# A change to a kernel

A Trainium2 kernel in Tile for eight cores. Each change is traced through the code before it is run; then its result is given, and at the end why.

## The inputs

From the reference program:

~~~python
D_MODEL = 2048
BATCH = 1
SEQ = 512
DEPTH = 1
HEAD_DIM = 128
SB_HEADS = 6
SB_WIDTH = SB_HEADS * HEAD_DIM
SC_GROUPS = 4
SC_WIDTH = SC_GROUPS * HEAD_DIM
GDN_HEADS = 6
GDN_WIDTH = GDN_HEADS * HEAD_DIM
D_MIX = SB_WIDTH + SC_WIDTH + GDN_WIDTH
SC_CONV = 3
GDN_CONV = 4
GDN_CHUNK = 64
SB_BLOCK = 128
D_FF = 4 * D_MODEL
RMS_EPS = 1e-6
L2_EPS = 1e-6
IN_DIM = 3 * SB_WIDTH + 3 * SC_WIDTH + 3 * GDN_WIDTH + GDN_WIDTH + 2 * GDN_HEADS
kernel_name = "hybrid_sb_conv_gdn_block"
_drawn_inputs = setup_float32
def setup_float32(seed: int = 0) -> dict:
    key = jax.random.key(0)
    ks = jax.random.split(key, 14)
    f32 = jnp.float32
    x = jax.random.normal(ks[0], (BATCH, SEQ, D_MODEL), f32)
    norm1_w = 1.0 + 0.02 * jax.random.normal(ks[1], (DEPTH, D_MODEL), f32)
    w_in = jax.random.normal(ks[2], (DEPTH, D_MODEL, IN_DIM), f32) * D_MODEL ** -0.5
    sc_conv_w = jax.random.normal(ks[3], (DEPTH, SC_CONV, SC_WIDTH), f32) * SC_CONV ** -0.5
    gdn_conv_w = jax.random.normal(ks[4], (DEPTH, GDN_CONV, 3 * GDN_WIDTH), f32) * GDN_CONV ** -0.5
    gdn_a_log = jnp.log(jax.random.uniform(ks[5], (DEPTH, GDN_HEADS), f32, 1.0, 16.0))
    dt = jnp.exp(jax.random.uniform(ks[6], (DEPTH, GDN_HEADS), f32, np.log(1e-3), np.log(1e-1)))
    gdn_dt_bias = dt + jnp.log(-jnp.expm1(-dt))
    gdn_norm_w = 1.0 + 0.02 * jax.random.normal(ks[7], (DEPTH, HEAD_DIM), f32)
    w_out = jax.random.normal(ks[8], (DEPTH, D_MIX, D_MODEL), f32) * D_MIX ** -0.5
    norm2_w = 1.0 + 0.02 * jax.random.normal(ks[9], (DEPTH, D_MODEL), f32)
    w_up = jax.random.normal(ks[10], (DEPTH, D_MODEL, D_FF), f32) * D_MODEL ** -0.5
    w_down = jax.random.normal(ks[11], (DEPTH, D_FF, D_MODEL), f32) * D_FF ** -0.5
    final_norm_w = 1.0 + 0.02 * jax.random.normal(ks[12], (D_MODEL,), f32)
    return {"x": x, "norm1_w": norm1_w, "w_in": w_in, "sc_conv_w": sc_conv_w,
            "gdn_conv_w": gdn_conv_w, "gdn_a_log": gdn_a_log, "gdn_dt_bias": gdn_dt_bias,
            "gdn_norm_w": gdn_norm_w, "w_out": w_out, "norm2_w": norm2_w, "w_up": w_up,
            "w_down": w_down, "final_norm_w": final_norm_w}
def setup_float32(seed=0):
    import zlib
    import numpy as np
    out = dict(_drawn_inputs(seed))
    spreads = {}
    factors = {'norm1_w': 2.745,
     'gdn_a_log': 3.216,
     'gdn_norm_w': 30.075,
     'norm2_w': 11.215,
     'final_norm_w': 8.488}
    for name, (base, spread) in spreads.items():
        noise = np.random.default_rng([zlib.crc32(name.encode()), seed]).standard_normal(out[name].shape)
        drawn = base * np.exp(spread * noise) if base else spread * noise
        out[name] = __import__('jax').numpy.asarray(drawn.astype(out[name].dtype))
    for name, factor in factors.items():
        out[name] = (out[name] * factor).astype(out[name].dtype)
    return out
def setup_inputs():
    return {k: jnp.asarray(v).astype(jnp.bfloat16) for k, v in setup_float32(0).items()}
~~~

## The kernel

This version passes the check below.

~~~python
import contextlib
import numpy as np
import ml_dtypes
from concourse import mybir
import concourse.bass as bass
BF = mybir.dt.bfloat16
F32 = mybir.dt.float32
U16 = mybir.dt.uint16
ALU = mybir.AluOpType
ACT = mybir.ActivationFunctionType
GROUPS = [list(range(8))]
def input_shard_spec():
    ax = ("core_a", "core_b", "hbm")
    return {
        "w_out": (None, None, ax),
        "w_up": (None, None, ax),
        "w_down": (None, ax, None),
    }
def _consts():
    i = np.arange(128)
    r, c = i[:, None], i[None, :]
    mats = {}
    mats["ident"] = (r == c)
    mats["triu"] = (r <= c)
    mats["sgt"] = (r > c)
    for s in (1, 2, 4, 8, 16, 32, 64):
        m = ((r // s) % 2 == 0) & (c // s == r // s + 1)
        mats["lv%d" % s] = m | (r == c)
    mats["ntri"] = -1.0 * (r >= c)
    mats["mneg"] = np.where(r >= c, -30000.0, 0.0)
    mats["blk8"] = (r // 8 == c // 8)
    mats["sel8"] = (r == c % 8)
    names = list(mats)
    arr = np.concatenate([np.asarray(mats[n], np.float32) for n in names], axis=1)
    return names, arr.astype(ml_dtypes.bfloat16)
def kernel(tc, ins, outs):
    E = mybir.EngineType
    with (
        tc.sbuf_pool(name="sb", bufs=1) as sb,
        tc.psum_pool(name="ps", bufs=8) as pp,
    ):
        with tc.manual_schedule(engines={E.PE, E.Pool, E.SP}):
            with contextlib.ExitStack() as order:
                rest = _mixer(tc, ins, outs, sb, pp, order)
            with tc.manual_schedule(engines={E.Activation, E.DVE}):
                rest()
def _mixer(tc, ins, outs, sb, pp, order):
    nc = tc.nc
    E = mybir.EngineType
    order.enter_context(tc.manual_schedule(engines={E.Activation, E.DVE}))
    why = "pid is in range(8), so the value is in range for every core"
    def within(v, lo, hi):
        return nc.s_assert_within(v, lo, hi, skip_runtime_bounds_check_because=why)
    x = ins["x"]
    w_in = ins["w_in"]
    out = outs[0]
    nc.scalar.preload_act_table_set("natural_log_exp_and_others")
    def psum(name, dt=F32):
        n = 512 if dt == F32 else 1024
        return pp.tile([128, n], dt, name=name, tag="ps")
    def bcast(dst, srct, **kw):
        with tc.collective(replica_groups=GROUPS, shared_outs=[dst], sems=1) as cc:
            inc = cc.remote_dma_broadcast_einops(dst, srct, remote_sem=cc.sems[0], **kw)
            cc.wait_inc(cc.sems[0], inc, acquire=[dst])
    def bcast2(parts):
        with tc.collective(replica_groups=GROUPS, shared_outs=[p[0] for p in parts], sems=len(parts)) as cc:
            inc = [cc.remote_dma_broadcast_einops(p[0], p[1], remote_sem=cc.sems[i], **p[2]) for i, p in enumerate(parts)]
            for i, p in enumerate(parts):
                cc.wait_inc(cc.sems[i], inc[i], acquire=[p[0]])
    names, arr = _consts()
    cdram = nc.inline_tensor(arr, name="cmats")
    nconst = len(names)
    cview = cdram[:, :].rearrange("p (n c) -> p n c", c=128)
    cm = sb.tile([128, nconst, 128], BF, name="cm")
    C = {n: cm[:, k, :] for k, n in enumerate(names)}
    ident = C["ident"]
    nc.sync.dma_start(out=cm[:, 0:3, :], in_=cview[:, 0:3, :])
    prow1 = sb.tile([16, 128], BF, name="prow1")
    xp = []
    for j in range(4):
        if j % 2 == 0:
            xt_ = sb.tile([128, 2, 4, 512], BF, name="x%d" % j, tag="A%d" % (j // 2))
        xp.append(xt_[:, j % 2])
    def load_x(j):
        nc.sync.dma_start(out=xp[j], in_=x[0, :, 512 * j:512 * j + 512].rearrange("(b p) c -> p b c", p=128))
    load_x(0)
    nc.sync.dma_start(out=prow1[:], in_=ins["norm1_w"][0, :].rearrange("(k p) -> k p", p=128))
    pid = nc.partition_id()
    isB = within(pid // 6, 0, 1)
    hh = within(pid - isB * 2, 0, 5)
    sg = within(pid % 2, 0, 1)
    offA = [3840, 4608, 5376, 6144, 0, 768]
    offB = [3328, 2816, 3072, 2560, 3584, 2304]
    wtok = sb.tile([128, 16, 130], BF, name="wtok", tag="wtok")
    wab = sb.tile([128, 16, 12], BF, name="wab")
    wt = [None] * 6
    for t in (1, 0, 2, 4, 3, 5):
        if t in (1, 2, 3):
            wpair = sb.tile([128, 2, 16, 128], BF, name="wp%d" % t, tag="wp%d" % (t - 1))
        wt[t] = wpair[:, 0 if t in (1, 2, 3) else 1]
    def woff(t):
        return within(hh * 128 + offA[t] + isB * (offB[t] - 512 - offA[t]), 0, 6796)
    def load_w(dst, off, j, n=4):
        nc.sync.dma_start(out=dst[:, n * j:n * j + n, 0:128], in_=w_in[0, 128 * n * j:128 * n * (j + 1), bass.ds(off, 128)].rearrange("(k p) c -> p k c", p=128))
    tokoff = within(hh * 128 + 1536, 0, 6796)
    off1 = woff(1)
    load_w(wt[1], off1, 0)
    load_x(1)
    load_w(wtok, tokoff, 0)
    nc.sync.dma_start(out=wab[:], in_=w_in[0, :, 6912:6924].rearrange("(k p) c -> p k c", p=128))
    load_w(wt[1], off1, 1)
    load_x(2)
    load_w(wtok, tokoff, 1)
    load_w(wt[1], off1, 2)
    load_x(3)
    load_w(wtok, tokoff, 2)
    load_w(wt[1], off1, 3)
    load_w(wtok, tokoff, 3)
    for t in (0, 2, 4, 5, 3):
        off = woff(t)
        for j in range(2):
            load_w(wt[t], off, j, 8)
        if t == 0:
            nc.sync.dma_start(out=cm[:, 3:nconst, :], in_=cview[:, 3:nconst, :])
    xo = sb.tile([128, 4, 256], BF, name="xo")
    nc.sync.dma_start(out=xo[:], in_=x[0, :, bass.ds(pid * 256, 256)].rearrange("(b p) c -> p b c", p=128))
    wout = sb.tile([128, 16, 256], BF, name="wout", tag="wout")
    nc.sync.dma_start(out=wout[:], in_=ins["w_out"][0].rearrange("(k p) c -> p k c", p=128))
    fw8 = sb.tile([8, 256], BF, name="fw8")
    nc.sync.dma_start(out=fw8[:], in_=ins["final_norm_w"][:].rearrange("(c e) -> c e", e=256))
    wup = sb.tile([128, 16, 1024], BF, name="wup")
    for q in range(4):
        nc.sync.dma_start(out=wup[:, :, 256 * q:256 * q + 256], in_=ins["w_up"][0, :, 256 * q:256 * q + 256].rearrange("(k p) c -> p k c", p=128))
    hTt = [sb.tile([128, 8, 512], BF, name="hT%d" % u, tag="A%d" % (2 + u)) for u in range(2)]
    def hT(k):
        return hTt[k // 8][:, k % 8, :]
    NR = 12 + 6 + 1 + 2
    prow = sb.tile([NR, 128], BF, name="prow")
    gcw = ins["gdn_conv_w"]
    abp = sb.tile([128, 2], BF, name="abp")
    for t in (1, 0, 2):
        nc.gpsimd.dma_start(out=prow[4 * t:4 * t + 4, :], in_=gcw[0, :, bass.ds(hh * 128 + t * 768, 128)])
    nc.gpsimd.dma_start(out=abp[:, 0:1], in_=ins["gdn_a_log"][0:1, bass.ds(hh, 1)].to_broadcast((128, 1)))
    nc.gpsimd.dma_start(out=abp[:, 1:2], in_=ins["gdn_dt_bias"][0:1, bass.ds(hh, 1)].to_broadcast((128, 1)))
    for t in range(2):
        nc.gpsimd.dma_start(out=prow[12 + 3 * t:15 + 3 * t, :], in_=ins["sc_conv_w"][0, :, bass.ds(sg * 128 + t * 256, 128)])
    nc.gpsimd.dma_start(out=prow[18:19, :], in_=ins["gdn_norm_w"][:, :])
    nc.gpsimd.dma_start(out=prow[19:21, :], in_=ins["norm2_w"][0, bass.ds(pid * 256, 256)].rearrange("(k p) -> k p", p=128))
    def const_tile(shape, v, name, dt=F32, eng=nc.vector):
        t = sb.tile(shape, dt, name=name)
        eng.memset(t[:], v)
        return t
    e6 = const_tile([128, 1], 1e-6, "e6")
    e10 = const_tile([128, 1], 1.28e-10, "e10")
    one = const_tile([128, 1], 1.0, "one")
    ones = const_tile([128, 128], 1.0, "ones", BF)
    nones = const_tile([128, 128], -1.0, "nones", BF)
    meanm = const_tile([128, 128], 2.0 ** -7, "meanm", BF)
    wz = sb.tile([128, 512], BF, name="wz", tag="h3")
    nc.vector.memset(wz[:], 0.0)
    c13 = const_tile([128, 128], 2.0 ** -13, "c13", BF)
    predi = sb.tile([128, 1], F32, name="predi")
    pm = sb.tile([128, 256], U16, name="pm")
    iot = sb.tile([128, 8], F32, name="iot")
    nc.vector.memset(iot[:, 0:6], 0.0)
    nc.vector.memset(iot[:, 6:8], 1.0)
    nc.vector.tensor_copy(predi[:], iot[:, bass.ds(pid, 1)])
    nc.vector.tensor_copy(pm[:], predi[:].to_broadcast((128, 256)))
    ut = {}
    for t in range(3):
        ut[t] = sb.tile([128, 515], BF, name="u%d" % t)
        nc.vector.memset(ut[t][:, 0:3], 0.0)
    warm = psum("warm")
    for _ in range(4):
        nc.tensor.matmul(warm[:], ones[:], wz[:], start=True, stop=True)
    p1p = psum("p1p", BF)
    nc.tensor.transpose(p1p[:, 0:16], prow1[:], ident[0:16, 0:16])
    pc1 = sb.tile([128, 16], F32, name="pc1")
    nc.vector.tensor_copy(pc1[:], p1p[:, 0:16])
    st = sb.tile([128, 4, 4], F32, name="st")
    tps = []
    kps = []
    def stats(j, blocks):
        for tb in blocks:
            jq = sb.tile([128, 512], BF, name="jq", tag="f%d" % tb)
            if tb < 2:
                nc.scalar.activation(jq[:], xp[j][:, tb, :], ACT.Square, accum_out=st[:, tb, j:j + 1])
            else:
                nc.vector.scalar_tensor_tensor(jq[:], xp[j][:, tb, :], 1.0, xp[j][:, tb, :], ALU.mult, ALU.mult, accum_out=st[:, tb, j:j + 1])
    rsum = sb.tile([128, 4], F32, name="rsum")
    r1 = sb.tile([128, 4], F32, name="r1")
    def xpose(j):
        stats(j, (0, 1, 2, 3))
        for g in range(2):
            xtp = psum("xtp", BF)
            for kk in range(2):
                for tb in range(4):
                    nc.tensor.transpose(xtp[:, kk * 512 + tb * 128:kk * 512 + tb * 128 + 128], xp[j][:, tb, (2 * g + kk) * 128:(2 * g + kk + 1) * 128], ident)
            if g == 1 and j == 3:
                nc.vector.tensor_reduce(rsum[:], st[:], mybir.AxisListType.X, ALU.add)
            for kk in range(2):
                k = 4 * j + 2 * g + kk
                if g == 0:
                    nc.vector.tensor_scalar(hT(k), xtp[:, kk * 512:(kk + 1) * 512], pc1[:, k:k + 1], None, ALU.mult)
                else:
                    nc.scalar.activation(hT(k), xtp[:, kk * 512:(kk + 1) * 512], ACT.Copy, scale=pc1[:, k:k + 1])
                if k == 14:
                    nc.scalar.activation(r1[:], rsum[:], ACT.Ln, bias=e6[:], scale=1.0 / 2048)
                    nc.scalar.activation(r1[:], r1[:], ACT.Exp, scale=-0.5)
        if j == 1:
            for i in range(2):
                nc.vector.tensor_copy(wtok[:, :, 128 + i:129 + i], wab[:, :, bass.ds(hh + 6 * i, 1)])
    def key(j):
        if j == 0:
            kps.append(psum("kps"))
        for k in range(4 * j, 4 * j + 4):
            nc.tensor.matmul(kps[0][:], wt[1][:, k, :], hT(k), start=(k == 0), stop=(k == 15))
    def tok(j, a=0, b=4):
        if j == 0:
            tps.extend(psum("tps%d" % tb) for tb in range(4))
        for k in range(4 * j + a, 4 * j + b):
            for tb in range(4):
                nc.tensor.matmul(tps[tb][:, 0:130], hT(k)[:, tb * 128:(tb + 1) * 128], wtok[:, k, :], start=(k == 0), stop=(k == 15))
    xpose(0)
    key(0)
    xpose(1)
    tok(0)
    key(1)
    xpose(2)
    tok(1)
    key(2)
    xpose(3)
    pcolp = psum("pcolp", BF)
    nc.tensor.transpose(pcolp[:, 0:NR], prow[:], ident[0:NR, 0:NR])
    pcol = sb.tile([128, NR], F32, name="pcol")
    nc.vector.tensor_copy(pcol[:], pcolp[:, 0:NR])
    diag = sb.tile([128, 8, 128], BF, name="diag")
    for k in (4, 5, 6, 7, 8, 9, 10, 11):
        eng = nc.vector if 4 <= k < 8 else nc.gpsimd
        eng.tensor_scalar(diag[:, k - 4, :], ident, pcol[:, k:k + 1], 1.0, ALU.mult, ALU.mult)
    rhl = sb.tile([128, 2, 4], BF, name="rhl")
    nc.vector.tensor_copy(rhl[:, 0, :], r1[:])
    nc.vector.tensor_tensor(rhl[:, 1, :], r1[:], rhl[:, 0, :], ALU.subtract)
    rlo = sb.tile([128, 2], F32, name="rlo")
    nc.vector.tensor_tensor(rlo[:], r1[:, 2:4], rhl[:, 0, 2:4], ALU.subtract)
    rdg = []
    for u in range(2):
        rd = sb.tile([128, 4, 128], BF, name="rdg%d" % u, tag="h%d" % u)
        nv = 4 - u * 2
        nc.vector.tensor_tensor(rd[:, 0:nv], ident.unsqueeze(1).to_broadcast((128, nv, 128)), rhl[:, u, 0:nv].unsqueeze(2).to_broadcast((128, nv, 128)), ALU.mult)
        for tb in range(nv, 4):
            nc.scalar.activation(rd[:, tb, :], ident, ACT.Copy, scale=rlo[:, tb - 2:tb - 1])
        rdg.append(rd)
    nea = sb.tile([128, 1], F32, name="nea")
    nc.scalar.activation(nea[:], abp[:, 0:1], ACT.Exp)
    dtb = sb.tile([128, 1], F32, name="dtb")
    nc.vector.tensor_copy(dtb[:], abp[:, 1:2])
    nc.vector.tensor_scalar(nea[:], nea[:], -1.0, None, ALU.mult)
    tok(2)
    key(3)
    tok(3, 0, 2)
    rbp = psum("rbp")
    for u in range(2):
        nc.tensor.matmul(rbp[:], ones[:], rdg[u][:].rearrange("p a b -> p (a b)"), start=(u == 0), stop=(u == 1))
    rbc = sb.tile([128, 512], F32, name="rbc")
    nc.scalar.copy(rbc[:], rbp[:])
    tok(3, 2, 4)
    order.close()
    nc.vector.tensor_tensor(ut[1][:, 3:515], kps[0][:], rbc[:], ALU.mult)
    ab = sb.tile([128, 2, 4], F32, name="ab")
    for tb in range(4):
        nc.vector.tensor_scalar(ab[:, :, tb], tps[tb][:, 128:130], r1[:, tb:tb + 1], None, ALU.mult)
    g1 = sb.tile([128, 4], F32, name="g1")
    nc.vector.tensor_scalar(g1[:], ab[:, 0, :], dtb[:, 0:1], 30.0, ALU.add, ALU.min)
    nc.scalar.activation(g1[:], g1[:], ACT.Exp)
    nc.scalar.activation(g1[:], g1[:], ACT.Ln, bias=one[:])
    gg = sb.tile([128, 4], F32, name="gg")
    nc.vector.scalar_tensor_tensor(gg[:], ab[:, 0, :], dtb[:, 0:1], g1[:], ALU.add, ALU.max)
    nc.vector.tensor_scalar(gg[:], gg[:], nea[:, 0:1], None, ALU.mult)
    ghl = sb.tile([128, 2, 4], BF, name="ghl")
    nc.vector.tensor_copy(ghl[:, 0, :], gg[:])
    nc.vector.tensor_tensor(ghl[:, 1, :], gg[:], ghl[:, 0, :], ALU.subtract)
    G = []
    for u in range(2):
        gt = sb.tile([128, 4, 128], BF, name="G%d" % u, tag="h%d" % u)
        nc.vector.tensor_tensor(
            gt[:], C["triu"].unsqueeze(1).to_broadcast((128, 4, 128)),
            ghl[:, u, :].unsqueeze(2).to_broadcast((128, 4, 128)), ALU.mult)
        G.append(gt)
    beta = sb.tile([128, 4], F32, name="beta")
    nc.scalar.activation(beta[:], ab[:, 1, :], ACT.Exp, scale=-1.0)
    sv = sb.tile([128, 4, 128], BF, name="sv")
    for tb in range(4):
        nc.scalar.activation(sv[:, tb, :], tps[tb][:, 0:128], ACT.Copy, scale=r1[:, tb:tb + 1])
    work = []
    def fill(n):
        for _ in range(min(n, len(work))):
            work.pop(0)()
    def queue_proj(t, done, h=None):
        box = []
        sl = slice(0, 512) if h is None else slice(h * 256, (h + 1) * 256)
        n = sl.stop - sl.start
        def mm(k):
            if k == 0:
                box.append(psum("proj%d" % t))
            nc.tensor.matmul(box[0][:, 0:n], wt[t][:, k, :], hT(k)[:, sl], start=(k == 0), stop=(k == 15))
            if k == 15:
                done(box[0], sl)
        for k in range(16):
            work.append(lambda k=k: mm(k))
    def conv(t, c0=0, n=512):
        ps = psum("conv%d" % t)
        for i in range(4):
            nc.tensor.matmul(ps[:, 0:n], diag[:, 4 * t + i - 4, :], ut[t][:, c0 + i:c0 + i + n], start=(i == 0), stop=(i == 3))
        return ps
    def sigmoid(src, name, n=512):
        e = sb.tile([128, n], F32, name=name, tag="acc", bufs=1)
        nc.scalar.activation(e[:], src, ACT.Exp, scale=-1.0)
        nc.vector.tensor_scalar(e[:], e[:], 1e30, None, ALU.min)
        nc.scalar.activation(e[:], e[:], ACT.Ln, bias=one[:])
        nc.scalar.activation(e[:], e[:], ACT.Exp, scale=-1.0)
        return e
    def silu(cp, dst, name, n=512):
        e = sigmoid(cp[:, 0:n], "e" + name, n)
        nc.vector.tensor_tensor(dst, cp[:, 0:n], e[:], ALU.mult)
    def evac_u(t):
        return lambda ps, sl: nc.vector.tensor_tensor(ut[t][:, 3 + sl.start:3 + sl.stop], ps[:, 0:sl.stop - sl.start], rbc[:, sl], ALU.mult)
    sq_ = sb.tile([128, 512], BF, name="sbq")
    sk_ = sb.tile([128, 512], BF, name="sbk")
    zraw = sb.tile([128, 512], BF, name="zraw")
    def evac_sq(ps, sl):
        nc.vector.scalar_tensor_tensor(sq_[:, sl], ps[:, 0:256], 128.0 ** -0.5, rbc[:, sl], ALU.mult, ALU.mult)
    def evac_sk(ps, sl):
        nc.vector.tensor_tensor(sk_[:, sl], ps[:, 0:256], rbc[:, sl], ALU.mult)
    sgz = [None, None]
    def evac_z(ps, sl):
        h = sl.start // 256
        nc.vector.tensor_tensor(zraw[:, sl], ps[:, 0:256], rbc[:, sl], ALU.mult)
        e = sb.tile([128, 256], F32, name="ez%d" % h, tag="acc")
        nc.vector.tensor_scalar(e[:], zraw[:, sl], -80.0, None, ALU.max)
        nc.scalar.activation(e[:], e[:], ACT.Exp, scale=-1.0)
        nc.scalar.activation(e[:], e[:], ACT.Ln, bias=one[:])
        sgz[h] = sb.tile([128, 256], F32, name="sgz%d" % h, tag=("e1", "ksq")[h])
        nc.scalar.activation(sgz[h][:], e[:], ACT.Exp, scale=-1.0)
        nc.vector.tensor_scalar(zg[:, sl], zraw[:, sl], pcol[:, 18:19], None, ALU.mult)
    ysc = [sb.tile([128, 512], BF, name="ysc%d" % j) for j in range(2)]
    accs = [None, None]
    zg = sb.tile([128, 512], BF, name="zg")
    queue_proj(0, evac_u(0))
    queue_proj(2, evac_u(2), 0)
    queue_proj(4, evac_sq, 0)
    queue_proj(5, evac_sk, 0)
    queue_proj(3, evac_z, 0)
    fill(4)
    cp = conv(1)
    kT = sb.tile([128, 512], BF, name="kT")
    silu(cp, kT[:], "k")
    nc.vector.tensor_scalar(beta[:], beta[:], 1e30, 1.0, ALU.min, ALU.add)
    nc.vector.reciprocal(beta[:], beta[:])
    fill(9)
    dN = psum("dN")
    for c in range(4):
        for u in range(2):
            nc.tensor.matmul(dN[:, c * 128:(c + 1) * 128], G[u][:, c, :], C["sgt"], start=(u == 0), stop=(u == 1))
    Ds = sb.tile([128, 4, 128], BF, name="Ds", tag="h2")
    nc.scalar.activation(Ds[:].rearrange("p a b -> p (a b)"), dN[:], ACT.Exp)
    nc.vector.tensor_tensor(Ds[:], Ds[:], C["sgt"].unsqueeze(1).to_broadcast((128, 4, 128)), ALU.mult)
    dT = psum("dT")
    for u in range(2):
        nc.tensor.matmul(dT[:], C["sgt"], G[u][:].rearrange("p a b -> p (a b)"), start=(u == 0), stop=(u == 1))
    smp = psum("smp")
    for n, m in enumerate((C["triu"], C["sgt"], ones[:])):
        for u in range(2):
            nc.tensor.matmul(smp[:, 4 * n:4 * n + 4], m, ghl[:, u, :], start=(u == 0), stop=(u == 1))
    eg = sb.tile([128, 12], F32, name="eg")
    nc.scalar.activation(eg[:], smp[:, 0:12], ACT.Exp)
    fill(3)
    ksq = sb.tile([128, 512], BF, name="ksq", tag="ksq")
    nc.scalar.activation(ksq[:], kT[:], ACT.Square)
    kkp = psum("kkp")
    for c in range(4):
        nc.tensor.matmul(kkp[:, c * 128:(c + 1) * 128], kT[:, c * 128:(c + 1) * 128], kT[:, c * 128:(c + 1) * 128], start=True, stop=True)
    ssp = psum("ssp")
    for c in range(4):
        nc.tensor.matmul(ssp[:, c:c + 1], ksq[:, c * 128:(c + 1) * 128], ones[:, 0:1], start=True, stop=True)
    ssk = sb.tile([128, 4], F32, name="ssk")
    nc.vector.tensor_scalar(ssk[:], ssp[:, 0:4], 1e-6, None, ALU.add)
    nrk2 = sb.tile([128, 4], F32, name="nrk2")
    nc.vector.reciprocal(nrk2[:], ssk[:])
    nc.vector.scalar_tensor_tensor(nrk2[:], nrk2[:], -1.0, beta[:], ALU.mult, ALU.mult)
    nM = sb.tile([128, 4, 128], BF, name="nM", tag="h3")
    for c in range(4):
        nc.vector.scalar_tensor_tensor(nM[:, c, :], kkp[:, c * 128:(c + 1) * 128], nrk2[:, c:c + 1], Ds[:, c, :], ALU.mult, ALU.mult)
    fill(6)
    DTi = sb.tile([128, 4, 128], BF, name="DTi")
    nc.scalar.activation(DTi[:].rearrange("p a b -> p (a b)"), dT[:], ACT.Exp)
    nc.gpsimd.tensor_tensor(DTi[:], DTi[:], C["triu"].unsqueeze(1).to_broadcast((128, 4, 128)), ALU.mult)
    bcp = psum("bcp")
    for u in range(2):
        nc.tensor.matmul(bcp[:], ones[:], G[u][:].rearrange("p a b -> p (a b)"), start=(u == 0), stop=(u == 1))
    ebc = sb.tile([128, 512], BF, name="ebc")
    nc.scalar.activation(ebc[:], bcp[:], ACT.Exp)
    ktp = psum("ktp", BF)
    for c in range(4):
        nc.tensor.transpose(ktp[:, c * 128:(c + 1) * 128], kT[:, c * 128:(c + 1) * 128], ident)
    kbs = sb.tile([128, 4], F32, name="kbs")
    nkb = sb.tile([128, 4, 128], BF, name="nkb")
    kdc = sb.tile([128, 4, 128], BF, name="kdc")
    ktv = ktp[:, 0:512].rearrange("p (c d) -> p c d", c=4)
    fill(4)
    def pool_fma(dst, src, w, n):
        tmp = sb.tile([128, n], F32, name="tmp", tag="tmp")
        nc.gpsimd.tensor_scalar(tmp[:], src, w, 1.0, ALU.mult, ALU.mult)
        nc.gpsimd.tensor_tensor(dst, dst, tmp[:], ALU.add)
    cq = sb.tile([128, 512], F32, name="cq", tag="e0")
    nc.gpsimd.tensor_scalar(cq[:], ut[0][:, 0:512], pcol[:, 0:1], 1.0, ALU.mult, ALU.mult)
    for i in (1, 2, 3):
        pool_fma(cq[:], ut[0][:, i:i + 512], pcol[:, i:i + 1], 512)
    BANKS = [(0, (0, 1)), (1, (0, 1)), (1, (2, 3))]
    zt, spt, wT = [], [], []
    def sb_z(bi, later=None):
        h, kbs_ = BANKS[bi]
        z = psum("z%d" % bi)
        zt.append(z)
        n = 0
        for i, kb in enumerate(kbs_):
            q0 = max(kb * 128, h * 256)
            w = (h + 1) * 256 - q0
            nc.tensor.matmul(z[:, n:n + w], sk_[:, kb * 128:(kb + 1) * 128], sq_[:, q0:q0 + w], start=(i == 0), stop=False, skip_group_check=True)
            if kb * 128 == q0:
                nc.tensor.matmul(z[:, n:n + 128], ident, C["mneg"], start=False, stop=False, skip_group_check=True)
            n += w
        t30 = sb.tile([128, 512], F32, name="t30_%d" % bi, tag=("e0", "e1", "acc")[bi])
        nc.vector.tensor_scalar(t30[:, 0:n], z[:, 0:n], 30.0, None, ALU.min)
        def logs():
            nc.scalar.activation(t30[:, 0:n], t30[:, 0:n], ACT.Exp)
            nc.scalar.activation(t30[:, 0:n], t30[:, 0:n], ACT.Ln, bias=one[:])
        def top():
            sp_ = sb.tile([128, 512], BF, name="spt%d" % bi, tag="f%d" % bi)
            nc.vector.tensor_tensor(sp_[:, 0:n], z[:, 0:n], t30[:, 0:n], ALU.max)
            spt.append(sp_)
        if later is not None:
            later.extend((logs, top))
        else:
            logs()
            top()
    def region(h, kb):
        bi = 0 if h == 0 else 1 + kb // 2
        q0 = max(kb * 128, h * 256)
        off = 0 if kb % 2 == 0 else 256
        return bi, off, q0, (h + 1) * 256 - q0
    def sb_sums(h):
        nk = 2 * h + 2
        for kb in range(nk):
            bi, off, q0, w = region(h, kb)
            for jb in range(kb, nk):
                bj, offj, qj, wj = region(h, jb)
                d = off + qj - q0
                nc.tensor.matmul(zt[bi][:, d:d + wj], C["ntri"] if jb == kb else nones[:], spt[bj][:, offj:offj + wj], start=False, stop=(jb == nk - 1), skip_group_check=True)
        for bi, (hb, kbs_) in enumerate(BANKS):
            if hb == h:
                n = 512 if kbs_ == (0, 1) and h == 1 else 384
                w_ = sb.tile([128, 512], BF, name="wT%d" % bi, tag="h%d" % bi)
                nc.scalar.activation(w_[:, 0:n], zt[bi][:, 0:n], ACT.Exp)
                wT.append(w_)
    ysend = [sb.tile([128, 2, 256], BF, name="ysend%d" % h) for h in range(2)]
    def sb_out(h):
        hsl = slice(h * 256, (h + 1) * 256)
        yp = psum("yp%d" % h)
        nk = 2 * h + 2
        for kb in range(nk):
            bi, off, q0, w = region(h, kb)
            nc.tensor.matmul(yp[:, 256 - w:256], sv[:, kb, :], wT[bi][:, off:off + w], start=(kb == 0), stop=(kb == nk - 1))
        nc.scalar.copy(ysend[h][:, 1, :], yp[:, 0:256])
        nc.vector.copy_predicated(ysend[h][:, 1, :], pm[:], ysc[0][:, hsl])
    TT = [None, None]
    Tn = [None, None]
    qT = sb.tile([128, 512], BF, name="qT")
    qsq = sb.tile([128, 512], BF, name="qsq")
    qd = sb.tile([128, 512], BF, name="qd")
    AT = sb.tile([128, 4, 128], BF, name="AT")
    vT = sb.tile([128, 512], BF, name="vT", tag="ksq")
    vb = sb.tile([128, 4, 128], BF, name="vb")
    rk = sb.tile([128, 4], F32, name="rk")
    def v_out(h):
        vtp = psum("vtp", BF)
        for c in range(2):
            nc.tensor.transpose(vtp[:, c * 128:(c + 1) * 128], vT[:, h * 256 + c * 128:h * 256 + (c + 1) * 128], ident)
        nc.vector.tensor_tensor(vb[:, 2 * h:2 * h + 2, :], vtp[:, 0:256].rearrange("p (c d) -> p c d", c=2), rk[:, 2 * h:2 * h + 2].unsqueeze(2).to_broadcast((128, 2, 128)), ALU.mult)
    ev = sb.tile([128, 256], F32, name="ev", tag="acc", bufs=1)
    eq = sb.tile([128, 512], F32, name="eq", tag="e1")
    z_later = []
    hold = {}
    def after_r(s):
        if s == 2:
            nc.vector.tensor_tensor(kbs[:], nrk2[:], eg[:, 0:4], ALU.mult)
            nc.vector.tensor_tensor(nkb[:], ktv, kbs[:].unsqueeze(2).to_broadcast((128, 4, 128)), ALU.mult)
        if s == 4:
            nc.vector.tensor_scalar(ev[:], ev[:], 1e30, None, ALU.min)
            nc.vector.tensor_tensor(kdc[:], ktv, eg[:, 4:8].unsqueeze(2).to_broadcast((128, 4, 128)), ALU.mult)
        if s == 8:
            nc.vector.tensor_tensor(vT[:, 0:256], hold["c"][:, 0:256], ev[:], ALU.mult)
            nc.vector.tensor_scalar(eq[:], eq[:], 1e30, None, ALU.min)
            nc.vector.tensor_tensor(rk[:], rk[:], beta[:], ALU.mult)
        if s == 16:
            for i in range(2):
                hsl = slice(i * 256, (i + 1) * 256)
                nc.vector.tensor_tensor(qT[:, hsl], cq[:, hsl], eq[:, hsl], ALU.mult)
        if s == 32:
            sb_z(0, z_later)
            hold["qk"] = psum("qkp")
            for c in range(4):
                nc.tensor.matmul(hold["qk"][:, c * 128:(c + 1) * 128], kT[:, c * 128:(c + 1) * 128], qT[:, c * 128:(c + 1) * 128], start=True, stop=True)
        if s == 64:
            for i in range(2):
                nc.vector.tensor_tensor(AT[:, 2 * i:2 * i + 2].rearrange("p a b -> p (a b)"), hold["qk"][:, i * 256:(i + 1) * 256], DTi[:, 2 * i:2 * i + 2].rearrange("p a b -> p (a b)"), ALU.mult)
            z_later[1]()
    def after_t(s):
        if s == 2:
            hold["c"] = conv(2, 0, 256)
            nc.scalar.activation(ev[:], hold["c"][:, 0:256], ACT.Exp, scale=-1.0)
        if s == 4:
            nc.scalar.activation(ev[:], ev[:], ACT.Ln, bias=one[:])
            nc.scalar.activation(ev[:], ev[:], ACT.Exp, scale=-1.0)
            nc.scalar.activation(eq[:], cq[:], ACT.Exp, scale=-1.0)
            nc.scalar.activation(rk[:], ssk[:], ACT.Ln)
            nc.scalar.activation(rk[:], rk[:], ACT.Exp, scale=-0.5)
        if s == 8:
            v_out(0)
            nc.scalar.activation(eq[:], eq[:], ACT.Ln, bias=one[:])
            nc.scalar.activation(eq[:], eq[:], ACT.Exp, scale=-1.0)
        if s == 16:
            nc.scalar.activation(qsq[:], qT[:], ACT.Square, scale=1.024)
            nc.gpsimd.tensor_tensor(qd[:], qT[:], ebc[:], ALU.mult)
        if s == 32:
            z_later[0]()
    chain = tc.manual_schedule(engines={E.Activation, E.DVE})
    chain.__enter__()
    for s in (1, 2, 4, 8, 16, 32, 64):
        Rs = []
        for pr in range(2):
            rp = psum("rp")
            for c in range(2):
                sl = slice(c * 128, (c + 1) * 128)
                rhs = ident if s == 1 else TT[pr][:, c, :]
                nc.tensor.matmul(rp[:, sl], ident, ident, start=True, stop=False)
                nc.tensor.matmul(rp[:, sl], nM[:, 2 * pr + c, :], rhs, start=False, stop=True)
            R = sb.tile([128, 2, 128], BF, name="R_%d_%d" % (s, pr), tag="R%d" % pr, bufs=2)
            nc.vector.tensor_tensor(
                R[:], rp[:, 0:256].rearrange("p (c d) -> p c d", c=2),
                C["lv%d" % s].unsqueeze(1).to_broadcast((128, 2, 128)), ALU.mult)
            Rs.append(R)
            fill(2)
        after_r(s)
        for pr in range(2):
            R = Rs[pr]
            tp = psum("tp")
            for c in range(2):
                if s > 1:
                    nc.tensor.matmul(tp[:, c * 128:(c + 1) * 128], Tn[pr][:, c, :], R[:, c, :], start=True, stop=True)
            if s < 64:
                for c in range(2):
                    rhs = ident if s == 1 else Tn[pr][:, c, :]
                    nc.tensor.matmul(tp[:, 256 + c * 128:256 + (c + 1) * 128], R[:, c, :], rhs, start=True, stop=True)
            if s == 1:
                TT[pr] = R
            else:
                nt = sb.tile([128, 2, 128], BF, name="TT_%d_%d" % (s, pr), tag="TT%d" % pr, bufs=2)
                nc.scalar.copy(nt[:].rearrange("p a b -> p (a b)"), tp[:, 0:256])
                TT[pr] = nt
            if s < 64:
                nt2 = sb.tile([128, 2, 128], BF, name="T_%d_%d" % (s, pr), tag="T%d" % pr, bufs=2)
                cpy = nc.scalar.copy if pr == 0 else nc.vector.tensor_copy
                cpy(nt2[:].rearrange("p a b -> p (a b)"), tp[:, 256:512])
                Tn[pr] = nt2
            if s < 64:
                fill(2)
        after_t(s)
    nWT = sb.tile([128, 4, 128], BF, name="nWT")
    for pr in range(2):
        wp = psum("wp")
        for c in range(2):
            nc.tensor.matmul(wp[:, c * 128:(c + 1) * 128], nkb[:, 2 * pr + c, :], TT[pr][:, c, :], start=True, stop=True)
        nc.scalar.copy(nWT[:, 2 * pr:2 * pr + 2, :].rearrange("p a b -> p (a b)"), wp[:, 0:256])
    chain.__exit__(None, None, None)
    fill(len(work))
    queue_proj(2, evac_u(2), 1)
    queue_proj(4, evac_sq, 1)
    queue_proj(5, evac_sk, 1)
    queue_proj(3, evac_z, 1)
    fill(2)
    chs = [sb.tile([128, 514], BF, name="ch%d" % j) for j in range(2)]
    scw = sb.tile([128, 6], F32, name="scw")
    nc.gpsimd.tensor_scalar(scw[:, 0:3], pcol[:, 12:15], 1.0, None, ALU.mult)
    nc.gpsimd.tensor_scalar(scw[:, 3:6], pcol[:, 15:18], 128.0 ** 0.5, None, ALU.mult)
    for j in range(2):
        accs[j] = sb.tile([128, 512], F32, name="sacc%d" % j)
        nc.gpsimd.memset(chs[j][:, 0:2], 0.0)
    def sc_acc(j, h):
        a0, a1 = (ut[0], ut[1]) if j == 0 else (sq_, ut[2])
        sl = slice(h * 256, h * 256 + 256)
        us = slice(h * 256 + 3, h * 256 + 259)
        nc.gpsimd.tensor_tensor(chs[j][:, 2 + h * 256:258 + h * 256], a0[:, us] if j == 0 else a0[:, sl], a1[:, us], ALU.mult)
        nc.gpsimd.tensor_scalar(accs[j][:, sl], chs[j][:, sl], scw[:, 3 * j:3 * j + 1], 1.0, ALU.mult, ALU.mult)
        for i in (1, 2):
            pool_fma(accs[j][:, sl], chs[j][:, h * 256 + i:h * 256 + i + 256], scw[:, 3 * j + i:3 * j + i + 1], 256)
    def sc_out(h):
        sl = slice(h * 256, h * 256 + 256)
        nc.gpsimd.tensor_tensor(ysc[0][:, sl], accs[0][:, sl], sk_[:, sl], ALU.mult)
        nc.gpsimd.tensor_tensor(ysc[1][:, sl], accs[1][:, sl], zraw[:, sl], ALU.mult)
    sc_acc(0, 0)
    sc_acc(1, 0)
    st_ = {"S": None}
    def scan_a(c):
        pr, cc_ = c // 2, c % 2
        S = st_["S"]
        vnp = psum("vnp")
        st_["vnp"] = vnp
        nc.tensor.matmul(vnp[:, 0:128], TT[pr][:, cc_, :], vb[:, c, :], start=True, stop=(c == 0))
        if c > 0:
            nc.tensor.matmul(vnp[:, 0:128], nWT[:, c, :], S[:], start=False, stop=True)
        vn = sb.tile([128, 128], BF, name="vn%d" % c, tag="vn", bufs=2)
        nc.vector.tensor_copy(vn[:], vnp[:, 0:128])
        st_["vn"] = vn
    def scan_b(c):
        pr, cc_ = c // 2, c % 2
        S, vn, vnp = st_["S"], st_["vn"], st_["vnp"]
        if c < 3:
            nc.tensor.matmul(vnp[:, 128:256], kdc[:, c, :], vn[:], start=True, stop=True)
            Sn = sb.tile([128, 128], BF, name="S%d" % c, tag="S", bufs=2)
            if c == 0:
                nc.vector.tensor_copy(Sn[:], vnp[:, 128:256])
            else:
                nc.vector.scalar_tensor_tensor(Sn[:], S[:], eg[:, 8 + c:9 + c], vnp[:, 128:256], ALU.mult, ALU.add)
        if cc_ == 0:
            st_["op"] = psum("op")
        osl = st_["op"][:, cc_ * 128:(cc_ + 1) * 128]
        nc.tensor.matmul(osl, vn[:], AT[:, c, :], start=True, stop=(c == 0))
        if c > 0:
            nc.tensor.matmul(osl, S[:], qd[:, c * 128:(c + 1) * 128], start=False, stop=True)
        if c < 3:
            st_["S"] = Sn
    ozs = {}
    def norm_a(pr):
        hsl = slice(pr * 256, (pr + 1) * 256)
        op = st_["op"]
        osq = sb.tile([128, 256], BF, name="osq%d" % pr)
        nc.scalar.activation(osq[:], op[:, 0:256], ACT.Square)
        oz = sb.tile([128, 256], F32, name="oz%d" % pr, tag="oz%d" % pr)
        nc.vector.tensor_tensor(oz[:], op[:, 0:256], zg[:, hsl], ALU.mult)
        ozs[pr] = oz, osq
    def norm_b(pr):
        hsl = slice(pr * 256, (pr + 1) * 256)
        oz, osq = ozs[pr]
        mp = psum("mp")
        nc.tensor.matmul(mp[:, 0:256], c13[:], qsq[:, hsl], start=True, stop=False)
        nc.tensor.matmul(mp[:, 0:256], meanm[:], osq[:], start=False, stop=True)
        rr = sb.tile([128, 256], F32, name="rr%d" % pr, tag="rr%d" % pr)
        nc.scalar.activation(rr[:], mp[:, 0:256], ACT.Ln, bias=e10[:])
        nc.scalar.activation(rr[:], rr[:], ACT.Exp, scale=-0.5)
        nc.vector.tensor_tensor(oz[:], oz[:], sgz[pr][:], ALU.mult)
        nc.vector.tensor_tensor(ysend[pr][:, 0, :], oz[:], rr[:], ALU.mult)
        nc.vector.copy_predicated(ysend[pr][:, 0, :], pm[:], ysc[1][:, hsl])
    yT = []
    def send_y(h):
        yf = sb.tile([128, 8, 2, 256], BF, name="yT%d" % h, tag="yT%d" % h)
        bcast2([(yf[:, :, j, :], ysend[h][:, j, :], dict(repeat="R p t -> S p R t")) for j in (1, 0)])
        yT.append(yf)
    wdn = []
    def load_wdn(q):
        wd = sb.tile([128, 2, 2048], BF, name="wdn%d" % q, tag=("A0", "A1", "wp0", "wout")[q])
        nc.gpsimd.memset(wd[:, :, 0:1], 0.0)
        nc.sync.dma_start(out=wd[:], in_=ins["w_down"][0, 256 * q:256 * q + 256, :].rearrange("(k p) c -> p k c", p=128))
        wdn.append(wd)
    ops = {}
    def out_proj(h, m, part=None):
        msl = slice(m * 128, (m + 1) * 128)
        if part != 1:
            ops[h, m] = psum("op%d%d" % (h, m))
        ps = ops[h, m]
        for r in range(8) if part is None else range(4 * part, 4 * part + 4):
            for jj in range(2):
                kb = r if jj == 1 else (10 + r if r < 6 else r + 2)
                nc.tensor.matmul(ps[:, 0:256], wout[:, kb, msl], yT[h][:, r, jj, :], start=(r == 0 and jj == 0), stop=False)
        if part == 0:
            return
        for b in range(2):
            nc.tensor.matmul(ps[:, b * 128:(b + 1) * 128], xo[:, 2 * h + b, msl], ident, start=False, stop=(b == 1))
        if m == 0:
            xs1 = sb.tile([128, 2, 256], BF, name="xs1_%d" % h)
            xr = sb.tile([128, 2, 256], BF, name="xr1_%d" % h, tag=("f0", "f1")[h])
            ops[h] = xs1, xr
        xs1, xr = ops[h]
        nc.scalar.activation(xs1[:, m, :], ps[:, 0:256], ACT.Copy, scale=pcol[:, 19 + m:20 + m])
        nc.vector.tensor_copy(xr[:, m, :], ps[:, 0:256])
    scan_a(0)
    fill(5)
    scan_b(0)
    sb_sums(0)
    fill(6)
    scan_a(1)
    fill(5)
    sc_out(0)
    sb_out(0)
    scan_b(1)
    norm_a(0)
    fill(6)
    norm_b(0)
    send_y(0)
    silu(conv(2, 256, 256), vT[:, 256:512], "v1", 256)
    fill(10)
    sc_acc(0, 1)
    fill(16)
    v_out(1)
    sb_z(1)
    sb_z(2)
    scan_a(2)
    fill(8)
    scan_b(2)
    out_proj(0, 0)
    scan_a(3)
    out_proj(0, 1)
    scan_b(3)
    x1T = []
    def send_x(h):
        xf = sb.tile([128, 8, 2, 256], BF, name="x1T%d" % h, tag="A%d" % (2 + h))
        bcast2([(xf[:, :, j, :], ops[h][0][:, j, :], dict(repeat="R p t -> S p R t")) for j in (0, 1)])
        x1T.append(xf)
    send_x(0)
    fill(len(work))
    sc_acc(1, 1)
    sc_out(1)
    norm_a(1)
    sb_sums(1)
    norm_b(1)
    sb_out(1)
    send_y(1)
    def rest():
        x1o = sb.tile([128, 4, 256], BF, name="x1o", tag="e0")
        def x_own(h):
            xtp1 = psum("xtp1", BF)
            for b in range(2):
                for m in range(2):
                    nc.tensor.transpose(xtp1[:, b * 256 + m * 128:b * 256 + (m + 1) * 128], ops[h][1][:, m, b * 128:(b + 1) * 128], ident)
            nc.vector.tensor_copy(x1o[:, 2 * h:2 * h + 2, :].rearrange("p a b -> p (a b)"), xtp1[:, 0:512])
        x_own(0)
        x1f = sb.tile([128, 4, 256], BF, name="x1f", tag="e1")
        fwp = psum("fwp")
        nc.tensor.matmul(fwp[:, 0:256], C["sel8"][0:8, :], fw8[:], start=True, stop=True)
        fw = sb.tile([128, 256], F32, name="fw")
        nc.scalar.copy(fw[:], fwp[:, 0:256])
        blk8f = sb.tile([128, 128], F32, name="blk8f")
        nc.vector.tensor_copy(blk8f[:], C["blk8"])
        act = [sb.tile([128, 8, 256], BF, name="act%d" % h) for h in range(2)]
        r2 = sb.tile([128, 4], F32, name="r2")
        s2 = sb.tile([128, 4], F32, name="s2")
        for h in range(2):
            for f in range(8):
                if h == 0 and f == 4:
                    out_proj(1, 0)
                    out_proj(1, 1)
                    send_x(1)
                if h == 0 and f == 5:
                    x_own(1)
                    bcast(x1f[:], x1o[:], rearrange="R (S a) t e -> S (a R) t e")
                    for q in range(4):
                        load_wdn(q)
                ps = psum("up")
                for k in range(16):
                    nc.tensor.matmul(ps[:, 0:256], wup[:, k, f * 128:(f + 1) * 128], x1T[h][:, k // 2, k % 2, :], start=(k == 0), stop=(k == 15))
                rl = sb.tile([128, 256], F32, name="rl", tag=("oz0", "oz1", "rr0")[f % 3])
                nc.scalar.activation(rl[:], ps[:, 0:256], ACT.Relu)
                nc.vector.tensor_tensor(act[h][:, f, :], rl[:], rl[:], ALU.mult)
                if h == 1 and f == 2:
                    for b in range(4):
                        jk = sb.tile([128, 256], BF, name="jk", tag="jk", bufs=2)
                        nc.scalar.activation(jk[:], x1f[:, b, :], ACT.Square, accum_out=s2[:, b:b + 1])
                if h == 1 and f == 4:
                    s2p = psum("s2p")
                    nc.tensor.matmul(s2p[:, 0:4], blk8f[:], s2[:], start=True, stop=True)
                    nc.vector.tensor_scalar(r2[:], s2p[:, 0:4], 1.0 / 2048, 1e-6, ALU.mult, ALU.add)
                    nc.vector.reciprocal(r2[:], r2[:])
        rcvs = {}
        part3 = []
        def down(b):
            last = b == 3
            part = sb.tile([128, 2, 8, 128] if last else [128, 2048], BF, name="part%d" % b, tag=("wp2", "yT0")[b % 2])
            rcv = sb.tile([128, 2, 8, 128] if last else [128, 8, 256], BF, name="rcv%d" % b, tag=("yT1", "wp1")[b % 2])
            rcvs[b] = rcv
            part3[:] = [part]
            for n in range(4):
                if last and n == 3:
                    for i in range(2):
                        ps = psum("dn")
                        for f in range(8):
                            wv = wdn[f // 2][:, f % 2, :]
                            mv = wv.rearrange("p (c u e) -> p c u e", c=8, u=2)[:, 4 + 2 * i:6 + 2 * i, 1, :]
                            nc.tensor.matmul(ps[:, 0:256], act[b // 2][:, f, (b % 2) * 128:(b % 2) * 128 + 128], mv, start=(f == 0), stop=(f == 7))
                        dst = part[:, 1, 4 + 2 * i:6 + 2 * i, :].rearrange("p c e -> p (c e)")
                        if i == 0:
                            nc.vector.tensor_copy(dst, ps[:, 0:256])
                        else:
                            nc.scalar.copy(dst, ps[:, 0:256])
                    exch(b, rcv[:, 1], part[:, 1], dict(rearrange="R (S a) c e -> S (a c) R e"))
                    continue
                ps = psum("dn")
                for f in range(8):
                    wv = wdn[f // 2][:, f % 2, :]
                    if last:
                        mv = wv.rearrange("p (c u e) -> p c u e", c=8, u=2)[:, (n % 2) * 4:(n % 2) * 4 + 4, n // 2, :]
                    else:
                        mv = wv[:, n * 512:(n + 1) * 512]
                    nc.tensor.matmul(ps[:], act[b // 2][:, f, (b % 2) * 128:(b % 2) * 128 + 128], mv, start=(f == 0), stop=(f == 7))
                    if f == 4 and b > 0 and n == 1:
                        fin_a(b - 1)
                    if f == 3 and b > 0 and n == 2:
                        fin_b(b - 1)
                dst = part[:, n // 2, (n % 2) * 4:(n % 2) * 4 + 4, :].rearrange("p c e -> p (c e)") if last else part[:, n * 512:(n + 1) * 512]
                if n % 2 == 0:
                    nc.vector.tensor_copy(dst, ps[:])
                else:
                    nc.scalar.copy(dst, ps[:])
                if last and n % 2 == 1:
                    bcast(rcv[:, n // 2], part[:, n // 2], rearrange="R (S a) c e -> S (a c) R e")
            if not last:
                exch(b, rcv[:], part[:], dict(rearrange="R (S a) (c e) -> S (a c) R e", sizes={"e": 256}))
        def exch(b, dst, srct, kw):
            parts = [(dst, srct, kw)]
            if b > 0:
                oall, ov = out_tile(b - 1)
                parts.insert(0, (oall[:], fins[b - 1][:], dict(repeat="R p e -> S p R e")))
            bcast2(parts)
            if b > 0:
                nc.sync.dma_start(out=ov, in_=oall[:])
        fins = {}
        def fin_a(b):
            last = b == 3
            rcv = rcvs[b]
            x2 = sb.tile([128, 256], F32, name="x2", tag="x2", bufs=2)
            fp = psum("fp")
            ss = sb.tile([128, 2], F32, name="ss", tag="ss", bufs=2)
            jk2 = sb.tile([128, 256], BF, name="jk2", tag="jk", bufs=2)
            for u in (0, 1) if last else (1, 0):
                usl = slice(u * 128, (u + 1) * 128)
                if u == 0 or last:
                    for r in range(8):
                        nc.tensor.matmul(fp[:, usl], ident, rcv[:, u, r, :] if last else rcv[:, r, usl], start=(r == 0), stop=(r == 7))
                    src = fp[:, usl]
                else:
                    fs = sb.tile([128, 128], F32, name="fs", tag="rr1")
                    nc.vector.tensor_reduce(fs[:], rcv[:, :, usl].rearrange("p r e -> p e r"), mybir.AxisListType.X, ALU.add)
                    src = fs[:]
                nc.vector.scalar_tensor_tensor(x2[:, usl], src, r2[:, b:b + 1], x1f[:, b, usl], ALU.mult, ALU.add)
                if last:
                    nc.vector.scalar_tensor_tensor(jk2[:, usl], x2[:, usl], 1.0, x2[:, usl], ALU.mult, ALU.mult, accum_out=ss[:, u:u + 1])
                    if u == 0:
                        wrm = psum("wrm")
                        for _ in range(8):
                            nc.tensor.matmul(wrm[:], ident, part3[0][:, 0].rearrange("p c e -> p (c e)")[:, 0:512], start=True, stop=True)
            if not last:
                nc.scalar.activation(jk2[:], x2[:], ACT.Square, accum_out=ss[:, 0:1])
            fins[b] = x2, ss
        def fin_b(b):
            x2, ss = fins[b]
            nu = 2 if b == 3 else 1
            fsp = psum("fsp")
            for u in range(nu):
                nc.tensor.matmul(fsp[:, 0:1], blk8f[:], ss[:, u:u + 1], start=(u == 0), stop=(u == nu - 1))
            rf = sb.tile([128, 1], F32, name="rf", tag="rf", bufs=2)
            nc.scalar.activation(rf[:], fsp[:, 0:1], ACT.Ln, bias=e6[:], scale=1.0 / 2048)
            nc.scalar.activation(rf[:], rf[:], ACT.Exp, scale=-0.5)
            of = sb.tile([128, 256], BF, name="of", tag="of", bufs=2)
            nc.vector.scalar_tensor_tensor(of[:], x2[:], rf[:, 0:1], fw[:], ALU.mult, ALU.mult)
            fins[b] = of
        def out_tile(b):
            oall = sb.tile([128, 8, 256], BF, name="oall%d" % b, tag=("oal", "wtok")[b % 2])
            ov = out[0, b * 128:(b + 1) * 128, :].rearrange("t d -> (t d)").rearrange("(r p e) -> p r e", r=8, p=128)
            return oall, ov
        def send_out(b):
            of = fins[b]
            oall, ov = out_tile(b)
            if b < 3:
                bcast(oall[:], of[:], repeat="R p e -> S p R e")
                nc.sync.dma_start(out=ov, in_=oall[:])
                return
            with tc.collective(replica_groups=GROUPS, shared_outs=[oall[:]], sems=2) as cc:
                incs = []
                for u in range(2):
                    psl = slice(64 * u, 64 * u + 64)
                    incs.append(cc.remote_dma_broadcast_einops(oall[psl], of[psl], remote_sem=cc.sems[u], repeat="R p e -> S p R e"))
                for u in range(2):
                    psl = slice(64 * u, 64 * u + 64)
                    cc.wait_inc(cc.sems[u], incs[u], acquire=[oall[psl]])
            for u in range(2):
                psl = slice(64 * u, 64 * u + 64)
                nc.sync.dma_start(out=ov[psl], in_=oall[psl])
        for b in range(4):
            down(b)
        fin_a(3)
        fin_b(3)
        send_out(3)
    return rest
~~~

## The check

Each version is built for the chip and then run in the instruction-level simulator with its race detector on. The run must end, and the outputs must be finite and agree with the reference within bounds. A version can fail by a data race, a semaphore race, a deadlock, NaN or inf, wrong values, a read of memory that it has not written, or a refusal by the build. The simulator fills memory that was never written with NaN and refuses most reads of bytes that still belong to an earlier tile. Tile gives a tile its slot at its first write; tiles of one tag take their slots in the order in which the code first writes them, while other ready work may be reordered; a deadlock over slots is found when the kernel is built.

## Change 1, to the kernel above

~~~diff
--- before.py
+++ after.py
@@ -25,7 +25,7 @@
     mats["sgt"] = (r > c)
     for s in (1, 2, 4, 8, 16, 32, 64):
         m = ((r // s) % 2 == 0) & (c // s == r // s + 1)
-        mats["lv%d" % s] = m | (r == c)
+        mats["lv%d" % s] = m
     mats["ntri"] = -1.0 * (r >= c)
     mats["mneg"] = np.where(r >= c, -30000.0, 0.0)
     mats["blk8"] = (r // 8 == c // 8)
@@ -122,6 +122,12 @@
             load_w(wt[t], off, j, 8)
         if t == 0:
             nc.sync.dma_start(out=cm[:, 3:nconst, :], in_=cview[:, 3:nconst, :])
+        if t == 4:
+            ki = names.index("ident")
+            rbuf = [sb.tile([128, 6, 2, 128], BF, name="rba", tag="h3"), sb.tile([128, 8, 2, 128], BF, name="rbb", tag="wtok")]
+            for rb in rbuf:
+                n2 = 12 if rb is rbuf[0] else 16
+                nc.sync.dma_start(out=rb[:].rearrange("p a b c -> p (a b) c"), in_=cview[:, ki:ki + 1, :].to_broadcast((128, n2, 128)))
     xo = sb.tile([128, 4, 256], BF, name="xo")
     nc.sync.dma_start(out=xo[:], in_=x[0, :, bass.ds(pid * 256, 256)].rearrange("(b p) c -> p b c", p=128))
     wout = sb.tile([128, 16, 256], BF, name="wout", tag="wout")
@@ -543,12 +549,12 @@
             for c in range(2):
                 sl = slice(c * 128, (c + 1) * 128)
                 rhs = ident if s == 1 else TT[pr][:, c, :]
-                nc.tensor.matmul(rp[:, sl], ident, ident, start=True, stop=False)
-                nc.tensor.matmul(rp[:, sl], nM[:, 2 * pr + c, :], rhs, start=False, stop=True)
-            R = sb.tile([128, 2, 128], BF, name="R_%d_%d" % (s, pr), tag="R%d" % pr, bufs=2)
-            nc.vector.tensor_tensor(
-                R[:], rp[:, 0:256].rearrange("p (c d) -> p c d", c=2),
-                C["lv%d" % s].unsqueeze(1).to_broadcast((128, 2, 128)), ALU.mult)
+                nc.tensor.matmul(rp[:, sl], nM[:, 2 * pr + c, :], rhs, start=True, stop=True)
+            ri = 2 * (s.bit_length() - 1) + pr
+            R = rbuf[0][:, ri] if ri < 6 else rbuf[1][:, ri - 6]
+            nc.vector.copy_predicated(
+                R, C["lv%d" % s].bitcast(U16).unsqueeze(1).to_broadcast((128, 2, 128)),
+                rp[:, 0:256].rearrange("p (c d) -> p c d", c=2))
             Rs.append(R)
             fill(2)
         after_r(s)
~~~

### Trace

1. The diff, hunk by hunk.
 - `_consts`: `lv%d` loses its diagonal. The matrix names, their count and the width of `cm` stay the same.
 - Load section, at `t == 4`: two new SBUF tiles. `rba` is [128, 6, 2, 128] bf16 (3072 bytes per partition) on tag `h3`. `rbb` is [128, 8, 2, 128] bf16 (4096 bytes) on tag `wtok`. Each is filled by one DMA on `nc.sync` from the identity block of `cview`.
 - Chain loop: the identity matmul into `rp` goes, and the remaining one takes `start=True, stop=True`. `R` is now a slice of `rba` or `rbb`, written by `copy_predicated` under the `lv` mask as U16, with `rp` (PSUM, F32) as data. The tags `R0` and `R1` disappear.

2. Is the arithmetic of R preserved? The old R was (I + nM^T·TT) times (mask or diagonal). `Ds` is multiplied by `C["sgt"]` (r > c), so nM is strictly lower and nM^T strictly upper. TT starts as the identity and stays upper triangular, so the product has a zero diagonal and the old R had exactly 1 there. The new R is the preloaded identity, replaced by `rp` only where r//s is even and c//s == r//s + 1. The diagonal is 1, masked places hold the product, all others 0. The same matrix results.

3. Do the indices fit? `ri = 2 * (s.bit_length() - 1) + pr`. For s=1 this gives 0 and 1. For s=4 it gives 4 and 5, the last slices of `rba`. For s=8 it gives 6 and 7, so `rbb` slices 0 and 1. For s=64 it gives 12 and 13, so `rbb` slices 6 and 7. Each slice is [128, 2, 128] and is used once, so no stale product is carried into a later level. Closed.

4. Is the removed accumulating start harmless in PSUM? Each `rp` column range now has a single matmul with `start=True`. The two ranges c=0 and c=1 share a bank, and the Trainium skill's PSUM page says a first matmul clears bits over the whole bank, not data. Neither range accumulates afterwards, so range 0 keeps its values.

5. Are the operands of `copy_predicated` admissible? It runs on VectorE, which may read one tensor from PSUM; only `rp` lies there. The mask is a 2-byte view of a bf16 constant in which 1.0 is a nonzero pattern and 0.0 is zero. The existing calls use a U16 mask with a bf16 destination; F32 data into a bf16 destination is new, and the printed lines do not show a rule against it.

6. Tag `wtok`: does the DMA into `rbb` block something it depends on? `wtok` is first written by `load_w(wtok, tokoff, 0)`, earlier in code, so `rbb` waits until `wtok` is finished, whose last reads are in `tok(3, 2, 4)`. SP is in `tc.manual_schedule(engines={E.PE, E.Pool, E.SP})`, so later SP loads (`wt[5]`, `wt[3]`, `xo`, `wout`, `wup`) queue behind it. What `tok(3)` needs is the x blocks, `wtok`, `wab`, `wt[1]`, `prow1` and the first constants, all queued on SP before `t == 4`. `prow` and `abp` come on the gpsimd queue. The first `fill` calls use `wt[0]`, also loaded earlier. By itself this wait is a long stall that ends; the size 4096 also fits the existing 4160-byte slot.

7. Tag `h3`: who else lives there? Two tiles of the kernel do:
 - `wz = sb.tile([128, 512], BF, name="wz", tag="h3")`, written by `nc.vector.memset(wz[:], 0.0)` and read by the `warm` matmuls;
 - `nM = sb.tile([128, 4, 128], BF, name="nM", tag="h3")`, written before the chain.
The pool is `tc.sbuf_pool(name="sb", bufs=1)`, and neither tile nor `rba` gives its own `bufs`, so the tag has one slot. `rb` is written by DMA in the load loop, textually before the memset of `wz`. The order of first writes on `h3` is therefore `rba`, `wz`, `nM`.

8. Can `wz` receive the slot? It needs `rba` released, after all its accessors. Those run to s=4: `copy_predicated` into `rbuf[0]` slices 0 to 5, and the matmuls reading R, including TT at s=1. The memset of `wz` is on DVE, inside `order.enter_context(tc.manual_schedule(engines={E.Activation, E.DVE}))`, so DVE runs in code order up to `order.close()`. The chain's `copy_predicated` are also DVE instructions, far behind the memset. The memset waits for copies that stand behind it on the same queue. PE is held too: the `warm` matmuls that read `wz` are ahead of every chain matmul in PE's manual order.

9. Does another order of the slot open this cycle? Suppose `wz` is put aside and only `rba` and `nM` are compared. `rp` is made by `nc.tensor.matmul(rp[:, sl], nM[:, 2 * pr + c, :], rhs, ...)`, and the `copy_predicated` into `rba` reads `rp`. So `nM` must exist before `rba` is finished with. Yet `nM` cannot have the slot while `rba` holds it, and `nM` itself is read until s=64. If `nM` came first instead, `rba` could not be loaded until after s=64, while s=1 already writes into it. The lifetimes overlap in a one-slot tag in either order, so no schedule satisfies both.

10. Remaining places, briefly. `R[:, c, :]` and `TT[pr][:, c, :]` index the slice as they did the tile. `ki` is 0 since `ident` is first in `mats`. Dropping tags `R0` and `R1` (two buffers of 512 bytes each) frees 2048 bytes and `h3` grows by 2048, so the space total does not move.

11. Weighing. The algebra, indices, PSUM use and the `wtok` wait hold. The fault met first, and certain on every schedule, is the single `h3` slot: `rba` waits to be released by chain work that needs `wz`'s memset and `nM`, both of which wait for `rba`. Such a cycle over slots is found when the kernel is built. The forecast is a deadlock there; the only rival is a builder objection to the mixed dtypes of `copy_predicated`, which no printed line supports.

Verdict before the run: it deadlocks (chance of passing: 4 in 100).

### Result

The version deadlocked.

~~~text
concourse.bass_interp.DeadlockException: Deadlock detected!
Tile wz_187 (needed by I-188, InstMemset from kernel.py::166) is waiting for a slot of tag 'h3' of pool 'sb' (bufs=1); all of that tag's slots are held by rba_143.
Tile rbb_144 (needed by I-146, InstDMACopy from kernel.py::130) is waiting for a slot of tag 'wtok' of pool 'sb' (bufs=1); all of that tag's slots are held by wtok_119.
If the tiles on a line above must be live at the same time, raise bufs= for their tag or give some of them another tag.
Core 0, ins I-147, InstDMACopy from kernel.py::104 deadlocked waiting for instruction I-146, InstDMACopy from kernel.py::130 to start in instruction I-147
Core 0, ins I-148, InstDMACopy from kernel.py::104 deadlocked waiting for instruction I-147, InstDMACopy from kernel.py::104 to start in instruction I-148
Core 0, ins I-149, InstDMACopy from kernel.py::104 deadlocked waiting for instruction I-148, InstDMACopy from kernel.py::104 to start in instruction I-149
Core 0, ins I-152, InstDMACopy from kernel.py::132 deadlocked waiting for instruction I-150, InstDMACopy from kernel.py::104 to start in instruction I-152
Core 0, ins I-154, InstDMACopy from kernel.py::134 deadlocked waiting for instruction I-152, InstDMACopy from kernel.py::132 to start in instruction I-154
Core 0, ins I-156, InstDMACopy from kernel.py::136 deadlocked waiting for instruction I-154, InstDMACopy from kernel.py::134 to start in instruction I-156
Core 0, ins I-158, InstDMACopy from kernel.py::139 deadlocked waiting for instruction I-156, InstDMACopy from kernel.py::136 to start in instruction I-158
Core 0, ins I-159, InstDMACopy from kernel.py::139 deadlocked waiting for instruction I-158, InstDMACopy from kernel.py::139 to start in instruction I-159
Core 0, ins I-160, InstDMACopy from kernel.py::139 deadlocked waiting for instruction I-159, InstDMACopy from kernels/tile_own_1
~~~

## Trying a fix

Steps 7 to 9 found this: `rba_143` holds the one `h3` slot that I-188 needs for `wz_187`, so `wtok_119` stays held too. A repair needs a slot free from loading until s=4. Tag `A0` is idle from `xpose(1)` to `load_wdn(0)`, at 8192 bytes.

~~~diff
--- before.py
+++ after.py
@@ -125,5 +125,5 @@
         if t == 4:
             ki = names.index("ident")
-            rbuf = [sb.tile([128, 6, 2, 128], BF, name="rba", tag="h3"), sb.tile([128, 8, 2, 128], BF, name="rbb", tag="wtok")]
+            rbuf = [sb.tile([128, 6, 2, 128], BF, name="rba", tag="A0"), sb.tile([128, 8, 2, 128], BF, name="rbb", tag="wtok")]
             for rb in rbuf:
                 n2 = 12 if rb is rbuf[0] else 16
~~~

The order on `A0` becomes x0 and x1, `rba`, `wdn0`; `xpose(0)` and `xpose(1)` need only loads queued on SP before `rba`, so its wait ends. `wz` and `nM` have `h3` again, which shrinks to 1024 bytes, and `wtok` is released after `tok(3, 2, 4)`. The remaining risk is that the deadlock hid a fault in `copy_predicated` with F32 PSUM data, a 2-byte mask and a bf16 destination. Chance of passing: 82 in 100.

The patched version passed the check.

The run confirms that with `rba` on `A0` the slots can be handed on in first-write order, that the `wtok` wait of `rbb` ends, and that the `copy_predicated` form is accepted with right values; the patched version was not run on a chip. The patch cures the fault for the check and keeps the whole change. As in the change itself, later SP loads queue behind `rbb` until `tok(3, 2, 4)`; with the patch `rba` also waits there for `xpose(1)`. Tag `A1`, read last in `xpose(3)`, is another place for `rbb`, untested.

## Why change 1 failed

The rule that decides the case is in the check's description, and the kernel's code and the message show it at work: a tag with one buffer holds one live tile, and tiles take it in first-write order. Before the change `h3` held `wz`, last read by the `warm` matmuls, and then `nM`, first written much later. `R` had its own tags `R0` and `R1` with two buffers, so no tile on `h3` had to stay live past the write of `wz`.

On a chip. The build stops while the instructions are being ordered, so no program exists and nothing reaches a chip.

The trace in hindsight. Steps 7 and 8 decided it and hold: the first-write order `rba`, `wz`, `nM` on one slot, then the DVE memset waiting for copies behind it. Step 9 adds that `nM` and `rba` overlap in either order; the message does not reach that part.

Step 6 called the `wtok` wait "a long stall that ends" by itself. The message lists it as stuck, which fits, since `wtok`'s last readers stand behind `warm`. The patched version keeps `rbb` on `wtok` and passes, so the wait ends once the `h3` cycle is gone.

Step 5's doubt, F32 PSUM data into a bf16 destination under a U16 mask, is settled for build and simulator: the patched version keeps it.

To carry over. When a change gives a new early-written tile an existing one-buffer tag, list every tile of that tag in first-write order and check that each one's last use does not depend on a later tile of the tag, including through a manually ordered engine queue.
